# A change to a kernel

A Trainium2 kernel in raw Bass for eight cores. Each change is traced through the code before it is run; then its result is given, and at the end why.

## The inputs

From the reference program:

~~~python
D_MODEL = 1024
BATCH = 1
SEQ = 256
DEPTH = 1
PLE_DIM = 256
MOBA_HEADS = 8
MOBA_HEAD_DIM = 64
MOBA_BLOCK = 256
MOBA_TOPK = 3
MOBA_Q_CHUNK = 32
ROPE_THETA = 500000.0
PARTIAL_ROT = MOBA_HEAD_DIM // 4
MOBA_W = MOBA_HEADS * MOBA_HEAD_DIM
MLA_HEADS = 8
MLA_Q_LORA = 512
MLA_KV_LORA = 256
MLA_NOPE = 64
MLA_ROPE = 32
MLA_V = 64
MLA_QK = MLA_NOPE + MLA_ROPE
MLA_ROPE_THETA = 10000.0
ATTN_Q_BLOCK = 128
PEER_HEADS = 8
PEER_N_KEYS = 128
PEER_N_EXPERTS = PEER_N_KEYS * PEER_N_KEYS
PEER_KEY_DIM = 256
PEER_TOPK = 16
PEER_TOKEN_CHUNK = 128
N_BRANCH = 2
IN_SPLITS = [MOBA_W, 2 * MOBA_W, 3 * MOBA_W, 3 * MOBA_W + MLA_Q_LORA,
             3 * MOBA_W + MLA_Q_LORA + MLA_KV_LORA,
             3 * MOBA_W + MLA_Q_LORA + MLA_KV_LORA + MLA_ROPE,
             3 * MOBA_W + MLA_Q_LORA + MLA_KV_LORA + MLA_ROPE + D_MODEL]
IN_COLS = 3 * MOBA_W + MLA_Q_LORA + MLA_KV_LORA + MLA_ROPE + N_BRANCH * D_MODEL
DEEPNORM_ALPHA = (2.0 * DEPTH) ** 0.25
NEG_INF = -1e30
def setup_inputs(seed: int = 0) -> dict:
    key = jax.random.key(seed)
    ks = jax.random.split(key, 24)
    f32 = jnp.float32
    L, D = DEPTH, D_MODEL
    def nrm(k, shape, scale):
        return jax.random.normal(k, shape, f32) * scale
    return {
        "x": nrm(ks[0], (BATCH, SEQ, D), 1.0),
        "p": nrm(ks[1], (DEPTH, BATCH, SEQ, PLE_DIM), 1.0),
        "w_in": nrm(ks[2], (L, D, IN_COLS), D ** -0.5),
        "b_gates": nrm(ks[3], (L, N_BRANCH, D), 0.02),
        "mla_q_norm": 1.0 + nrm(ks[4], (L, MLA_Q_LORA), 0.02),
        "w_q_up": nrm(ks[5], (L, MLA_Q_LORA, MLA_HEADS * MLA_QK), MLA_Q_LORA ** -0.5),
        "mla_kv_norm": 1.0 + nrm(ks[6], (L, MLA_KV_LORA), 0.02),
        "w_kv_up": nrm(ks[7], (L, MLA_KV_LORA, MLA_HEADS * (MLA_NOPE + MLA_V)), MLA_KV_LORA ** -0.5),
        "w_branch_moba": nrm(ks[8], (L, MOBA_W, D), MOBA_W ** -0.5),
        "w_branch_mla": nrm(ks[9], (L, MLA_HEADS * MLA_V, D), (MLA_HEADS * MLA_V) ** -0.5),
        "w_out": nrm(ks[10], (L, D, D), D ** -0.5 * DEEPNORM_BETA),
        "ln1_g": 1.0 + nrm(ks[11], (L, D), 0.02),
        "ln1_b": nrm(ks[12], (L, D), 0.02),
        "peer_w_q": nrm(ks[13], (L, D, PEER_HEADS * PEER_KEY_DIM), D ** -0.5),
        "peer_sub_keys": nrm(ks[14], (L, PEER_HEADS, 2, PEER_N_KEYS, PEER_KEY_DIM // 2), (PEER_KEY_DIM // 2) ** -0.5),
        "peer_u": nrm(ks[15], (L, PEER_N_EXPERTS, D), D ** -0.5),
        "peer_v": nrm(ks[16], (L, PEER_N_EXPERTS, D), DEEPNORM_BETA),
        "w_ple_proj": nrm(ks[17], (L, PLE_DIM, D), PLE_DIM ** -0.5 * DEEPNORM_BETA),
        "w_ple_gate": nrm(ks[18], (L, D, D), D ** -0.5),
        "b_ple_gate": nrm(ks[19], (L, D), 0.02),
        "ln2_g": 1.0 + nrm(ks[20], (L, D), 0.02),
        "ln2_b": nrm(ks[21], (L, D), 0.02),
    }
def setup_inputs(seed=0):
    import zlib
    import numpy as np
    out = dict(_drawn_inputs(seed))
    spreads = {}
    factors = {'b_gates': 8.0,
     'mla_q_norm': 7.383,
     'mla_kv_norm': 5.68,
     'b_ple_gate': 30.446,
     'ln2_g': 8.792,
     'ln2_b': 8.126}
    for name, (base, spread) in spreads.items():
        noise = np.random.default_rng([zlib.crc32(name.encode()), seed]).standard_normal(out[name].shape)
        drawn = base * np.exp(spread * noise) if base else spread * noise
        out[name] = __import__('jax').numpy.asarray(drawn.astype(out[name].dtype))
    for name, factor in factors.items():
        out[name] = (out[name] * factor).astype(out[name].dtype)
    return out
~~~

## The kernel

This version passes the check below. Parts that the changes do not touch are left out, as marked.

~~~python
from contextlib import ExitStack
import numpy as np
import concourse.bass as bass
from concourse import mybir
CORES = 8
P = 128
D = 1024
T = 256
NT = T // P
KD = D // P
TC = T // CORES
Q = P // TC
DQ = D // Q
KQ = DQ // P
H = 8
DH = 64
ROT = DH // 4
QLORA, KVLORA, ROPE = 512, 256, 32
DQK = DH + ROPE
W = H * DH
Q0, K0, V0, CQ0, CKV0 = 0, W, 2 * W, 3 * W, 3 * W + QLORA
GATE0 = CKV0 + KVLORA + ROPE
CKR = KVLORA + ROPE
KL, KK, KW = QLORA // P, KVLORA // P, W // P
PH, NK, DKH, TK = 8, 128, 128, 16
HP = 2 * PH
HQ = HP // Q
PLE = 256
KP = PLE // P
EXPERTS = NK * NK
GATHERS = PH * TK // Q
SLOTS = 8
LATE = 2
EXPERTS_FROM = (0, TK // 2, TK)
PLE_EARLY = 3
WE = 4
HALVES = 2
HC = DQ // HALVES
PROJ_BANKS = (2, 6)
ROUTE_BANKS = ((4, 5, 6), (0, 1, 3))
ALPHA = 2.0 ** 0.25
LN_EPS, RMS_EPS = 1e-5, 1e-6
NEG = -1e30
LOWEST = -3.0e38
# ... lines 45 to 47 left out
ALU = mybir.AluOpType
ACT = mybir.ActivationFunctionType
AX_X = mybir.AxisListType.X
M_ID, M_TOK, M_IOTA, M_COLS = 0, P, P + TC, P + TC + TK
HEAD = KD * (T + CKR)
C_POS, C_ROPE = 0, 1
ROPE_W = ROT + ROPE
OWN = NT
C_QN = C_ROPE + (NT + 1) * ROPE_W
C_KVN = C_QN + KL
C_P = C_KVN + KK
C_COLS = C_P + KP * TC
R_GATE, R_LN1, R_PLE, R_LN2 = 0, 2, 4, 5
ROWS = 7
R_POS, R_SEL = ROWS * DQ, ROWS * DQ + T
ROW_CHUNKS = R_SEL // 512
KB = 1024
class Steps:
    def __init__(self, sem):
        self.sem = sem
        self.n = 0
    def done(self, ins):
        ins.then_inc(self.sem, 1)
        self.n += 1
    def wait(self, eng):
        eng.wait_ge(self.sem, self.n)
def memory(nc):
    m = {}
    base = -(-nc.sbuf_base // 32) * 32
    def put(name, shape, off, dt=F32):
        m[name] = nc.alloc_sbuf_tensor_at(name, shape, dt, offset=base + off)
        return off + -(-int(np.prod(shape[1:])) * 4 // 32) * 32
    a, b, c, d = 0, 32 * KB, 64 * KB, 84 * KB
    o = put("w_k", [P, KD, W], a)
    o = put("w_v", [P, KD, W], o)
    assert o <= b
    put("w_br", [P, 2 * KW, D], a)
    put("pwq1", [P, KD, D], a)
    o = put("w_q", [P, KD, W], b)
    o = put("w_cq", [P, KD, QLORA], o)
    assert o <= c
    put("w_gate1", [P, KD, D], b)
    put("pwq0", [P, KD, D], b)
    o = put("w_q_up", [P, KL, H * DQK], c)
    o = put("w_kv_up", [P, KK, 2 * W], o)
    assert o <= d
    o = put("subk", [P, HP, NK], c)
    put("w_ple_proj", [P, HALVES * KP, Q * HC], o)
    put("w_gate0", [P, KD, D], d)
    put("w_out", [P, KD, D], d)
    put("w_ple_gate", [P, KD, D], d)
    for s in range(SLOTS):
        half = SLOTS // 2
        put(f"uv{s}", [P, 2 * D], (b if s < half else a) + s % half * 2 * D * 4)
    o = put("made", [P, M_COLS], d + 32 * KB)
    o = put("steps", [P, P], o, I32)
    o = put("turns", [P, TC], o, I32)
    o = put("count", [P, TK], o, I32)
    o = put("rows", [P, ROWS, DQ], o)
    o = put("mask", [P, T], o)
    o = put("x_own", [P, DQ], o)
# ... lines 109 to 166 left out
    o = put("yT", [P, 2, P], o)
    o = put("sig", [P, 2, DQ], o)
    o = put("mergedT", [P, KQ, P], o)
    o = put("z", [P, DQ], o)
    o = put("h", [P, DQ], o)
    o = put("hT", [P, KQ, P], o)
    assert base + o <= nc.sbuf_usable_end, (base + o, nc.sbuf_usable_end)
    head = m["head"][:, 0:HEAD].rearrange("p (k d) -> p k d", k=KD)
    m["xT"], m["w_ckv"], m["consts"] = head[:, :, 0:T], head[:, :, T:T + CKR], m["head"][:, HEAD:HEAD + C_COLS]
    return m
WIDE = ("w_k", "w_q", "w_v", "w_cq", "w_gate0", "w_gate1", "w_br", "w_out", "pwq0", "pwq1")
BLOCKS = ("w_ple_gate", "w_ple_proj")
GAP = 1024
HEAD_PARTS = (0, HEAD // 2, HEAD + C_COLS)
PIECES = {"head": 2, "rows4": 1, "w_k": 2, "w_q": 1, "w_v": 2, "w_cq": 1, "w_kv_up": 1, "w_q_up": 1,
          "w_gate0": 1, "w_gate1": 1, "w_br": 2, "w_out": 4, "subk": 1, "pwq0": 4, "pwq1": 4, "w_ple_gate": KD,
          "w_ple_proj": HALVES * KP}
SIGNALS = (
    "rows_full rows_ready x_own_full x_own_ready ckv_full k_full q_full cq_full cq_mean_full v_full ckvT_full krT_full kT_full qT_full cqT_full qup_full knT_full "
    "vm_full gate_full qmT_full scores_full probsT_full y_full yT_full branch_full mergedT_full mix_full mean_full "
    "var_full hT_full hrep_full pq_full pqT_full sims_full proj_full rT_full logits_full mean2_full var2_full "
    "ckv_squared cq_squared k_copied q_copied cq_copied krT_ready kT_ready qz_ready v_ready knT_ready vm_ready "
    "qm_split sig_ready probs_ready probsT_ready yT_ready mergedT_ready hT_ready hrep_ready pq_ready pqT_ready "
    "ckv_root cq_root std_ready std2_ready centred bias2_ready gate_exp gelu_ready ple_sig rT_even rT_odd "
    "zeroed steps_made consts_made ckv_ready k_roped q_roped ckvT_ready cqT_ready qm_roped nmax_ready gate_biased y_ready merged_ready "
    "mean_part var_part h_ready experts_ready gate_in dot_ready diag_ready r_ready mean2_part var2_part out_ready "
    "late_experts_ready out_written values_done dve_step").split()
def rope(nc, dve, dv, src, dst, tmp, table, heads, rot, done):
    half = rot // 2
    cos = table[:, 0:half].unsqueeze(1).to_broadcast([P, heads, half])
    sin = table[:, half:rot].unsqueeze(1).to_broadcast([P, heads, half])
    a, b = (tmp[:, i, 0:heads * rot].rearrange("p (h d) -> p h d", d=rot) for i in range(2))
    for part in (slice(0, half), slice(half, rot)):
        dv.done(nc.vector.tensor_tensor(a[:, :, part], src[:, :, part], cos, ALU.mult))
    dv.done(nc.vector.scalar_tensor_tensor(out=b[:, :, 0:half], in0=src[:, :, half:rot], scalar=-1.0, in1=sin, op0=ALU.mult,
                                           op1=ALU.mult))
    dv.done(nc.vector.tensor_tensor(b[:, :, half:rot], src[:, :, 0:half], sin, ALU.mult))
    dv.wait(dve)
    done.done(nc.vector.tensor_tensor(dst, a, b, ALU.add))
    done.wait(dve)
def program(nc, io):
# ... lines 208 to 211 left out
    pT = m["consts"][:, C_P:C_P + KP * TC].rearrange("p (k t) -> p k t", k=KP)
    rows, small = m["rows"], m["small"]
    ss, rs = small[:, 0:NT], small[:, NT:2 * NT]
    cq_ss, cq_rs = small[:, 4:5], small[:, 5:6]
# ... lines 216 to 220 left out
    with ExitStack() as ctx:
        ps = [ctx.enter_context(nc.psum_tensor(f"bank{b}", [P, 512], F32)) for b in range(8)]
        s = {n: ctx.enter_context(nc.semaphore(n)) for n in SIGNALS}
        loaded = {n: [ctx.enter_context(nc.semaphore(f"{n}_piece{i}_in")) for i in range(count)] for n, count in PIECES.items()}
        v_in = [ctx.enter_context(nc.semaphore(f"late_v{i}_in")) for i in range(LATE)]
        uv_in = [ctx.enter_context(nc.semaphore(f"uv_slot{i}_in")) for i in range(SLOTS)]
        block = ctx.enter_context(nc.Block())
        def tile(bank, c, a, b):
            return ps[bank][c * TC:(c + 1) * TC, a:b]
        def cut(x, c):
            return x[:, c * TC:(c + 1) * TC]
        def arrived(eng, name, k=0):
            steps = m[name].shape[1] // PIECES[name]
            if k % steps == 0:
                eng.wait_ge(loaded[name][k // steps], 16)
        @block.sync
        def _(sp):
            def load(name, pieces=None):
                steps = m[name].shape[1] // PIECES[name]
                for i in range(PIECES[name]) if pieces is None else pieces:
                    k = slice(i * steps, (i + 1) * steps)
                    sp.dma_start(m[name][:, k], io[name][:, k]).then_inc(loaded[name][i], 16)
            for i in range(PIECES["head"]):
                part = slice(HEAD_PARTS[i], HEAD_PARTS[i + 1])
                sp.dma_start(m["head"][:, part], io["head"][:, part]).then_inc(loaded["head"][i], 16)
            for name in ("rows4", "w_k", "w_q", "w_cq", "w_v", "w_kv_up", "w_q_up", "w_gate0"):
                load(name)
            sp.wait_ge(s["cq_full"], 1)
            load("w_gate1")
            sp.wait_ge(s["v_full"], 1)
            load("w_br")
            sp.wait_ge(s["gate_full"], 1)
            load("w_out")
            sp.wait_ge(s["gate_full"], 2)
            load("pwq0")
            sp.wait_ge(s["qup_full"], 1)
            sp.wait_ge(s["vm_full"], NT)
            load("subk")
            sp.wait_ge(s["branch_full"], 2)
            load("pwq1")
            sp.wait_ge(s["mix_full"], 1)
            load("w_ple_gate", range(PLE_EARLY))
            sp.wait_ge(s["out_ready"], 1)
            sp.dma_start(io["out"], m["y_out"][:]).then_inc(s["out_written"], 16)
            sp.wait_ge(s["out_written"], 16)
        @block.gpsimd
        def _(pool):
            def gather(dst, table, index, arrived):
                pool.indirect_dma_start(out=dst, out_offset=None, in_=table, in_offset=bass.IndirectOffsetOnAxis(ap=index, axis=0)
                                        ).then_inc(arrived, 16)
            nc.gpsimd.iota(m["steps"][:], pattern=[[-1, P]], base=0, channel_multiplier=1)
            nc.gpsimd.iota(m["count"][:], pattern=[[1, TK]], base=0, channel_multiplier=0).then_inc(s["steps_made"], 1)
            for g in range(GATHERS - LATE):
                if g in EXPERTS_FROM:
                    pool.wait_ge(s["experts_ready"], EXPERTS_FROM.index(g) + 1)
                if g >= SLOTS:
                    pool.wait_ge(s["values_done"], g - SLOTS + 1)
                else:
                    pool.wait_ge(s["pq_full"], g // (SLOTS // 2) + 1)
                gather(m[f"uv{g % SLOTS}"][:], io["uv"], m["expert"][:, g:g + 1], uv_in[g % SLOTS])
            halves = io["uv"].rearrange("e (w d) -> (e w) d", w=2)
            pool.wait_ge(s["late_experts_ready"], 1)
            for w in range(2):
                for i in range(LATE):
                    g = GATHERS - LATE + i
                    pool.wait_ge(s["values_done"], g - SLOTS + 1)
                    gather(m[f"uv{g % SLOTS}"][:, w * D:(w + 1) * D], halves, m["half_row"][:, w, i:i + 1],
                           (uv_in[g % SLOTS], v_in[i])[w])
            for k in range(PLE_EARLY, KD):
                pool.dma_start(m["w_ple_gate"][:, k], io["w_ple_gate"][:, k]).then_inc(loaded["w_ple_gate"][k], 16)
            for k in range(HALVES * KP):
                pool.dma_start(m["w_ple_proj"][:, k], io["w_ple_proj"][:, k]).then_inc(loaded["w_ple_proj"][k], 16)
        @block.tensor
        def _(pe):
            def all_tokens(name, bank, full):
                cols = m[name].shape[2]
                for k in range(KD):
                    arrived(pe, name, k)
                    for n in range(NT):
                        last = nc.tensor.matmul(ps[bank + n][:, 0:cols], m["xT"][:, k, n * P:(n + 1) * P],
                                                m[name][:, k, :], start=(k == 0), stop=(k == KD - 1))
                last.then_inc(full, 1)
            def quartered(bank, at, cols, stationary, name, first=True, begin=0, steps=None):
                steps = m[name].shape[1] if steps is None else steps
                for k in range(steps):
                    arrived(pe, name, begin + k)
                    for c in range(Q):
                        last = nc.tensor.matmul(tile(bank, c, at, at + cols), stationary(k),
                                                m[name][:, begin + k, c * cols:(c + 1) * cols],
                                                start=(first and k == 0), stop=(k == steps - 1))
                return last
            def turn(bank, at, x, width=P):
                return nc.tensor.transpose(ps[bank][0:width, at:at + P], x, ident)
            own = lambda k: m["xT"][:, k, 0:TC]
            of = lambda x: lambda k: cut(m[x][:, k % KQ, :], k // KQ)
            for k in range(KD):
                if k % (KD // PIECES["head"]) == 0:
                    pe.wait_ge(loaded["head"][k // (KD // PIECES["head"])], 16)
                for n in range(NT):
                    last = nc.tensor.matmul(ps[n][:, 0:CKR], m["xT"][:, k, n * P:(n + 1) * P], m["w_ckv"][:, k, :],
                                            start=(k == 0), stop=(k == KD - 1))
            last.then_inc(s["ckv_full"], 1)
            arrived(pe, "rows4")
            for i in range(ROW_CHUNKS):
                nc.tensor.matmul(ps[4 + i][:, :], m["rows4"][:, R_SEL:R_SEL + P], m["rows4"][:, i * 512:(i + 1) * 512],
                                 start=True, stop=True).then_inc(s["rows_full"], 1)
            all_tokens("w_k", 2, s["k_full"])
            pe.wait_ge(s["consts_made"], 1)
            for k in range(KD):
                c, i = divmod(k, KQ)
                last = nc.tensor.matmul(tile(7, c, i * P, (i + 1) * P), own(k), ident, start=True, stop=True)
            last.then_inc(s["x_own_full"], 1)
            pe.wait_ge(s["ckv_ready"], NT)
            for k in range(KK):
                for n in range(NT):
                    last = turn(0, (k * NT + n) * P, m["ckv"][:, n, k * P:(k + 1) * P])
            last.then_inc(s["ckvT_full"], 1)
            for n in range(NT):
                last = turn(1, n * P, m["ckv"][:, n, KVLORA:CKR], ROPE)
            last.then_inc(s["krT_full"], 1)
            quartered(6, 0, P, own, "w_q").then_inc(s["q_full"], 1)
            pe.wait_ge(s["x_own_ready"], 1)
            quartered(7, 0, P, own, "w_cq").then_inc(s["cq_full"], 1)
            for n in range(NT):
                pe.wait_ge(s["k_roped"], n + 1)
                for c in range(KW):
                    last = turn(2 + n, c * P, m["k"][:, n, c * P:(c + 1) * P])
                last.then_inc(s["kT_full"], 1)
            pe.wait_ge(s["cq_copied"], 1)
            turn(7, P, m["cq"][:]).then_inc(s["cqT_full"], 1)
            pe.wait_ge(s["q_roped"], 1)
            turn(6, P, m["q"][:]).then_inc(s["qT_full"], 1)
            all_tokens("w_v", 4, s["v_full"])
            pe.wait_ge(s["kT_ready"], NT)
            pe.wait_ge(s["cq_squared"], 1)
            nc.tensor.matmul(ps[3][:, 0:1], m["avg"][:], cq_ss, start=True, stop=True).then_inc(s["cq_mean_full"], 1)
            arrived(pe, "w_kv_up")
            pe.wait_ge(s["ckvT_ready"], 1)
            pe.wait_ge(s["krT_ready"], 1)
            for c in range(KW):
                for k in range(KK):
                    last = nc.tensor.matmul(ps[c // 2][:, c % 2 * T:(c % 2 + 1) * T],
                                            m["w_kv_up"][:, k, c * P:(c + 1) * P], m["ckvT"][:, k, :],
                                            start=(k == 0), stop=(k == KK - 1))
                if c % 2:
                    last.then_inc(s["knT_full"], 1)
            pe.wait_ge(s["cq_root"], 1)
            for n in range(NT):
                for k in range(KK):
                    last = nc.tensor.matmul(ps[2 + n][:, 0:W], m["ckvT"][:, k, n * P:(n + 1) * P],
                                            m["w_kv_up"][:, k, W:2 * W], start=(k == 0), stop=(k == KK - 1))
                last.then_inc(s["vm_full"], 1)
            pe.wait_ge(s["cqT_ready"], 1)
            quartered(7, 2 * P, 2 * DQK, lambda k: cut(m["cqT"], k), "w_q_up").then_inc(s["qup_full"], 1)
            pe.wait_ge(s["qz_ready"], 1)
            pe.wait_ge(s["v_ready"], NT)
            for e in range(2):
                for c in range(Q):
                    last = nc.tensor.matmul(tile(4, c, e * T, (e + 1) * T), cut(m["qz"][:, e, :], c), m["kT"][:, c, :],
                                            start=True, stop=True)
            last.then_inc(s["scores_full"], 1)
            pe.wait_ge(s["vm_ready"], NT)
            quartered(2, 0, DQ, own, "w_gate0").then_inc(s["gate_full"], 1)
            pe.wait_ge(s["qm_roped"], 2)
            turn(7, 0, m["qm"][:, 0:P])
            for e in range(2):
                last = turn(7, (1 + e) * P, m["qm"][:, P + e * ROPE:P + (e + 1) * ROPE], ROPE)
            last.then_inc(s["qmT_full"], 1)
            pe.wait_ge(s["qm_split"], 1)
            pe.wait_ge(s["knT_ready"], 2)
            for e in range(2):
                for c in range(Q):
                    nc.tensor.matmul(tile(5, c, e * T, (e + 1) * T), cut(m["qnz"][:, e, :], c), m["knT"][:, c, :],
                                     start=True, stop=False)
                    last = nc.tensor.matmul(tile(5, c, e * T, (e + 1) * T), cut(m["qrT"][:, e, :], c), m["krT"][:],
                                            start=False, stop=True)
            last.then_inc(s["scores_full"], 1)
            for b in range(2):
                pe.wait_ge(s["probs_ready"], 2 * b + 2)
                for e in range(2):
                    for n in range(NT):
                        last = turn(6 + b, (e * NT + n) * P, m["probs"][:, 2 * b + e, n * P:(n + 1) * P])
                last.then_inc(s["probsT_full"], 1)
            quartered(3, 0, DQ, own, "w_gate1").then_inc(s["gate_full"], 1)
            for b, values in enumerate(("v", "vm")):
                pe.wait_ge(s["probsT_ready"], b + 1)
                for e in range(2):
                    for n in range(NT):
                        for c in range(Q):
                            h = 2 * c + e
                            last = nc.tensor.matmul(tile(b, c, e * DH, (e + 1) * DH), cut(m["probsT"][:, 2 * b + e, n, :], c),
                                                    m[values][:, n, h * DH:(h + 1) * DH], start=(n == 0), stop=(n == NT - 1))
                last.then_inc(s["y_full"], 1)
            for b in range(2):
                pe.wait_ge(s["y_ready"], 2 * b + 2)
                turn(b, P, m["y"][:, b, :]).then_inc(s["yT_full"], 1)
            for b in range(2):
                pe.wait_ge(s["yT_ready"], b + 1)
                quartered(4 + b, 0, DQ, lambda k: cut(m["yT"][:, b, :], k), "w_br", begin=b * KW, steps=KW).then_inc(s["branch_full"], 1)
            pe.wait_ge(s["merged_ready"], 1)
            for i in range(KQ):
                last = turn(6, i * P, m["z"][:, i * P:(i + 1) * P])
            last.then_inc(s["mergedT_full"], 1)
            pe.wait_ge(s["mergedT_ready"], 1)
            quartered(7, 0, DQ, of("mergedT"), "w_out").then_inc(s["mix_full"], 1)
            pe.wait_ge(s["mean_part"], 1)
            nc.tensor.matmul(ps[0][:, 0:1], m["avg"][:], sums[:, 0:1], start=True, stop=True).then_inc(s["mean_full"], 1)
            pe.wait_ge(s["var_part"], 1)
            nc.tensor.matmul(ps[0][:, 2:3], m["avg"][:], squares[:, 0:1], start=True, stop=True).then_inc(s["var_full"], 1)
            pe.wait_ge(s["h_ready"], 1)
            for i in range(KQ):
                last = turn(1, i * P, m["h"][:, i * P:(i + 1) * P])
            last.then_inc(s["hT_full"], 1)
            def repeat(c):
                nc.tensor.matmul(ps[(2, 7)[c // 2]][:, c % 2 * DQ:(c % 2 + 1) * DQ], m["select"][:, c].rearrange("p j t -> p (j t)"),
                                 m["h"][:], start=True, stop=True).then_inc(s["hrep_full"], 1)
            repeat(0)
            pe.wait_ge(s["hT_ready"], 1)
            for e, (pq, turned, sims) in enumerate(ROUTE_BANKS):
                quartered(pq, 0, 2 * DKH, of("hT"), f"pwq{e}").then_inc(s["pq_full"], 1)
                pe.wait_ge(s["pq_ready"], e + 1)
                for i in range(2):
# ... lines 443 to 448 left out
                for i in range(2):
                    for c in range(Q):
                        last = nc.tensor.matmul(tile(sims, c, i * NK, (i + 1) * NK), cut(m["pqT"][:, 2 * e + i, :], c),
                                                m["subk"][:, HQ * c + 2 * e + i, :], start=True, stop=True)
                last.then_inc(s["sims_full"], 1)
                if e == 0:
                    repeat(2)
                    repeat(3)
            for c in range(Q):
                nc.tensor.matmul(tile(4, c, 0, DQ), cut(ident, c), rows[:, R_PLE, :], start=True, stop=False)
            for g in range(GATHERS):
                pe.wait_ge(s["diag_ready"], g + 1)
# ... lines 461 to 471 left out
            pe.wait_ge(s["rT_odd"], 1)
            quartered(4, 0, DQ, of("rT"), "w_ple_gate", first=False).then_inc(s["logits_full"], 1)
            for i in range(HALVES):
                for k in range(KP):
# ... lines 476 to 481 left out
            for i in range(HALVES):
                first, final = i == 0, i == HALVES - 1
                pe.wait_ge(s["mean2_part"], i + 1)
                mean = nc.tensor.matmul(ps[0][:, 0:1], m["avg"][:], sums2[:, i:i + 1], start=first, stop=final)
                if final:
                    mean.then_inc(s["mean2_full"], 1)
                pe.wait_ge(s["var2_part"], i + 1)
                square = nc.tensor.matmul(ps[3][:, 0:1], m["avg"][:], squares2[:, i:i + 1], start=first, stop=final)
            square.then_inc(s["var2_full"], 1)
        @block.scalar
        def _(act):
            def copy(dst, src):
                return nc.scalar.activation(dst, src, ACT.Copy)
            def spread(i, z, centred, var_part, var_full, std_ready):
                nc.scalar.activation(warm[:, 0:1], ident[:, 0:1], ACT.Sqrt)
                act.wait_ge(centred, 1)
                nc.scalar.activation(m["squared"][:], z, ACT.Square, accum_out=squares[:, i:i + 1]).then_inc(var_part, 1)
                act.wait_ge(var_full, 1)
                nc.scalar.activation(root[:, i:i + 1], ps[0][:, 2:3], ACT.Sqrt, bias=ln_eps).then_inc(std_ready, 1)
            act.wait_ge(s["ckv_full"], 1)
            for n in range(NT):
                nc.scalar.activation(m["sig"][:, n, :], ps[n][:, 0:KVLORA], ACT.Square,
                                     accum_out=ss[:, n:n + 1]).then_inc(s["ckv_squared"], 1)
            act.wait_ge(s["zeroed"], 1)
            act.wait_ge(s["ckv_squared"], NT)
            nc.scalar.activation(rs, ss, ACT.Sqrt, bias=rms_eps, scale=1.0 / KVLORA).then_inc(s["ckv_root"], 1)
            for i in range(ROW_CHUNKS):
                act.wait_ge(s["rows_full"], i + 1)
                chunk = rows[:].rearrange("p r d -> p (r d)")[:, i * 512:min((i + 1) * 512, ROWS * DQ)]
                copy(chunk, ps[4 + i][:, 0:chunk.shape[1]]).then_inc(s["rows_ready"], 1)
            act.wait_ge(s["k_full"], 1)
# ... lines 513 to 528 left out
            for e in range(2):
                r = slice(e * DH, (e + 1) * DH)
                last = copy(m["qz"][r, e, :], ps[6][r, P:2 * P])
            last.then_inc(s["qz_ready"], 1)
            act.wait_ge(s["v_full"], 1)
            for n in range(NT):
# ... lines 535 to 540 left out
            for n in range(NT):
                act.wait_ge(s["vm_full"], n + 1)
                copy(m["vm"][:, n, :], ps[2 + n][:, 0:W]).then_inc(s["vm_ready"], 1)
            act.wait_ge(s["qmT_full"], 1)
            for e in range(2):
# ... lines 546 to 558 left out
            for b in range(2):
                act.wait_ge(s["gate_biased"], b + 1)
                nc.scalar.activation(m["sig"][:, b, :], m["sig"][:, b, :], ACT.Sigmoid).then_inc(s["sig_ready"], 1)
            act.wait_ge(s["mergedT_full"], 1)
            copy(m["mergedT"][:].rearrange("p i t -> p (i t)"), ps[6][:, 0:DQ]).then_inc(s["mergedT_ready"], 1)
# ... lines 564 to 597 left out
        def _(dve):
            dv = Steps(s["dve_step"])
            ckv_ready, k_roped, q_roped, qm_roped = (Steps(x) for x in (s["ckv_ready"], s["k_roped"], s["q_roped"], s["qm_roped"]))
            def table(which, rot):
                o = C_ROPE + which * ROPE_W + (0 if rot == ROT else ROT)
                return m["consts"][:, o:o + rot]
            def scale_and_shift(i, z, gain, std_ready, out, done):
                dv.done(nc.vector.tensor_tensor(out, z, rows[:, gain, :], ALU.mult))
                dve.wait_ge(std_ready, 1)
                dv.done(nc.vector.reciprocal(root[:, i:i + 1], root[:, i:i + 1]))
                dv.wait(dve)
                nc.vector.scalar_tensor_tensor(out=out, in0=out, scalar=root[:, i:i + 1], in1=rows[:, gain + 1, :],
                                               op0=ALU.mult, op1=ALU.add).then_inc(done, 1)
            nc.vector.memset(rms_eps, RMS_EPS)
            nc.vector.memset(ln_eps, LN_EPS)
# ... lines 613 to 615 left out
            dve.wait_ge(s["steps_made"], 1)
            dv.done(nc.vector.tensor_scalar(ident, m["steps"][:], 0, None, ALU.is_equal))
            dv.done(nc.vector.tensor_copy(iota16, m["count"][:]))
            dv.done(nc.vector.tensor_scalar(m["turns"][:], m["steps"][:, 0:TC], TC - 1, None, ALU.bitwise_and))
            dv.wait(dve)
            dv.done(nc.vector.tensor_scalar(tok, m["turns"][:], 0, None, ALU.is_equal))
            dv.wait(dve)
            nc.vector.tensor_copy(m["select"][:], ident.rearrange("p (c t) -> p c t", c=Q).unsqueeze(2).to_broadcast([P, Q, Q, TC]))
            nc.vector.tensor_scalar(m["avg"][:].rearrange("p (j t) -> p j t", j=Q), tok.unsqueeze(1).to_broadcast([P, Q, TC]),
                                    1.0 / D, None, ALU.mult)
            dve.wait_ge(loaded["head"][1], 16)
            dve.wait_ge(s["rows_ready"], ROW_CHUNKS)
# ... lines 628 to 632 left out
            for n in range(NT):
                dv.done(nc.vector.tensor_scalar(m["ckv"][:, n, 0:KVLORA], ps[n][:, 0:KVLORA], rs[:, n:n + 1], None, ALU.mult))
                rope(nc, dve, dv, ps[n][:, KVLORA:CKR].unsqueeze(1), m["ckv"][:, n, KVLORA:CKR].unsqueeze(1), m["rope_tmp"],
                     table(n, ROPE), 1, ROPE, ckv_ready)
# ... lines 637 to 639 left out
                rope(nc, dve, dv, x, x, m["rope_tmp"], table(n, ROT), H, ROT, k_roped)
            dve.wait_ge(s["ckvT_full"], 1)
            nc.vector.tensor_tensor(m["ckvT"][:], ps[0][:, :].rearrange("p (k t) -> p k t", t=T),
                                    m["consts"][:, C_KVN:C_KVN + KK].unsqueeze(2).to_broadcast([P, KK, T]),
                                    ALU.mult).then_inc(s["ckvT_ready"], 1)
            dve.wait_ge(s["q_copied"], 1)
            x = m["q"][:].rearrange("p (h d) -> p h d", d=DH)[:, :, 0:ROT]
            rope(nc, dve, dv, x, x, m["rope_tmp"], table(OWN, ROT), 2, ROT, q_roped)
            dve.wait_ge(s["cq_root"], 1)
            dv.done(nc.vector.reciprocal(cq_rs, cq_rs))
            dve.wait_ge(s["cqT_full"], 1)
            nc.vector.tensor_tensor(m["cqT"][:].rearrange("p (c t) -> p c t", c=Q),
                                    ps[7][:, P:2 * P].rearrange("p (c t) -> p c t", c=Q),
                                    m["consts"][:, C_QN:C_QN + KL].unsqueeze(2).to_broadcast([P, KL, TC]),
                                    ALU.mult).then_inc(s["cqT_ready"], 1)
            dv.wait(dve)
            dve.wait_ge(s["qup_full"], 1)
            qm_roped.done(nc.vector.tensor_scalar(m["qm"][:], ps[7][:, 2 * P:2 * P + 2 * DQK], cq_rs, None, ALU.mult))
            qm_roped.wait(dve)
            x = m["qm"][:, P:2 * DQK].rearrange("p (e d) -> p e d", e=2)
            rope(nc, dve, dv, x, x, m["rope_tmp"], table(OWN, ROPE), 2, ROPE, qm_roped)
            for i in range(4):
                b, e = divmod(i, 2)
                dve.wait_ge(s["scores_full"], b + 1)
                dv.done(nc.vector.tensor_tensor_reduce(
                    out=m["probs"][:, i, :], in0=ps[4 + b][:, e * T:(e + 1) * T], in1=m["mask"][:],
                    scale=(DH ** -0.5, DQK ** -0.5)[b], scalar=LOWEST, op0=ALU.add, op1=ALU.max, accum_out=mx[:, i:i + 1]))
                dv.wait(dve)
                nc.vector.tensor_scalar(nmx[:, i:i + 1], mx[:, i:i + 1], -1.0, None, ALU.mult).then_inc(s["nmax_ready"], 1)
            dve.wait_ge(s["gate_full"], 1)
            nc.vector.tensor_tensor(m["sig"][:, 0, :], ps[2][:, 0:DQ], rows[:, R_GATE, :], ALU.add).then_inc(s["gate_biased"], 1)
            dve.wait_ge(s["probs_ready"], 4)
            dv.done(nc.vector.reciprocal(rden, den))
            dv.wait(dve)
            for b in range(2):
                dve.wait_ge(s["y_full"], b + 1)
                for e in range(2):
                    i = 2 * b + e
                    nc.vector.tensor_scalar(m["y"][:, b, e * DH:(e + 1) * DH], ps[b][:, e * DH:(e + 1) * DH],
                                            rden[:, i:i + 1], None, ALU.mult).then_inc(s["y_ready"], 1)
            dve.wait_ge(s["gate_full"], 2)
            nc.vector.tensor_tensor(m["sig"][:, 1, :], ps[3][:, 0:DQ], rows[:, R_GATE + 1, :], ALU.add).then_inc(s["gate_biased"], 1)
            for b in range(2):
                dve.wait_ge(s["sig_ready"], b + 1)
                dve.wait_ge(s["branch_full"], b + 1)
                dv.done(nc.vector.tensor_tensor(m["sig"][:, b, :], ps[4 + b][:, 0:DQ], m["sig"][:, b, :], ALU.mult))
            dv.wait(dve)
            nc.vector.tensor_tensor(m["z"][:], m["sig"][:, 0, :], m["sig"][:, 1, :], ALU.add).then_inc(s["merged_ready"], 1)
            dve.wait_ge(s["mix_full"], 1)
            nc.vector.scalar_tensor_tensor(out=m["z"][:], in0=m["x_own"][:], scalar=ALPHA, in1=ps[7][:, 0:DQ], op0=ALU.mult,
                                           op1=ALU.add, accum_out=sums[:, 0:1]).then_inc(s["mean_part"], 1)
            dve.wait_ge(s["mean_full"], 1)
            nc.vector.tensor_scalar(m["z"][:], m["z"][:], ps[0][:, 0:1], None, ALU.subtract).then_inc(s["centred"], 1)
            dve.wait_ge(s["centred"], 1)
            scale_and_shift(0, m["z"][:], R_LN1, s["std_ready"], m["h"][:], s["h_ready"])
# ... lines 695 to 708 left out
            def name_experts(e, lo, hi):
                n, these = hi - lo, slice(lo, hi)
                dv.done(nc.vector.tensor_scalar(m["bab"][:, e, 0, these], m["bpos"][:, e, these], 4, None, ALU.logical_shift_right))
                dv.done(nc.vector.tensor_scalar(m["bab"][:, e, 1, these], m["bpos"][:, e, these], TK - 1, None, ALU.bitwise_and))
                dv.wait(dve)
                dv.done(nc.vector.tensor_copy(m["babf"][:, e, :, these], m["bab"][:, e, :, these]))
# ... lines 715 to 721 left out
                dv.wait(dve)
                dv.done(nc.vector.tensor_reduce(m["key"][:, e, :, these], eq, AX_X, ALU.add))
                dv.wait(dve)
                nc.vector.scalar_tensor_tensor(out=m["expert"][:, e * TK + lo:e * TK + hi], in0=m["key"][:, e, 0, these],
                                               scalar=float(NK), in1=m["key"][:, e, 1, these], op0=ALU.mult,
                                               op1=ALU.add).then_inc(s["experts_ready"], 1)
            for e in range(2):
                dve.wait_ge(s["sims_full"], e + 1)
# ... lines 730 to 734 left out
                dv.done(nc.vector.tensor_tensor(m["cand"][:, e, :].rearrange("p (a b) -> p a b", a=TK),
                                                m["topv"][:, 2 * e, :].unsqueeze(2).to_broadcast(grid),
                                                m["topv"][:, 2 * e + 1, :].unsqueeze(1).to_broadcast(grid), ALU.add))
                dv.wait(dve)
                cand, cand2, best, bpos = m["cand"][:, e, :], m["cand2"][:, e, :], m["best"][:, e, :], m["bpos"][:, e, :]
# ... lines 740 to 754 left out
            dv.done(nc.vector.scalar_tensor_tensor(out=m["expert_last"][:], in0=m["key"][:, 1, 0, last], scalar=float(NK),
                                                   in1=m["key"][:, 1, 1, last], op0=ALU.mult, op1=ALU.add))
            dv.wait(dve)
            dv.done(nc.vector.tensor_scalar(m["half_row"][:, 0, :], m["expert_last"][:], 2.0, None, ALU.mult))
            nc.vector.tensor_scalar(m["half_row"][:, 1, :], m["expert_last"][:], 2.0, 1.0, ALU.mult,
                                    ALU.add).then_inc(s["late_experts_ready"], 1)
            nc.vector.tensor_scalar(nbest, m["best"][:, :, 0], -1.0, None, ALU.mult).then_inc(s["gate_in"], 1)
            dve.wait_ge(s["gate_exp"], 1)
            dv.done(nc.vector.reciprocal(inverse, total))
            dv.wait(dve)
            for e in range(2):
                dv.done(nc.vector.tensor_scalar(m["gates"][:, e * TK:(e + 1) * TK], m["ex"][:, e, :], inverse[:, e:e + 1],
                                                None, ALU.mult))
            dv.wait(dve)
            def diagonal(g):
                dve.wait_ge(s["gelu_ready"], g + 1)
                if g >= WE:
                    dve.wait_ge(s["values_done"], g - WE + 1)
                nc.vector.tensor_scalar(m["w_diag"][:, g % WE, :], tok, m["act_gelu"][:, g:g + 1], m["gates"][:, g:g + 1],
                                        ALU.mult, ALU.mult).then_inc(s["diag_ready"], 1)
# ... lines 775 to 786 left out
            nc.vector.scalar_tensor_tensor(out=m["r"][:], in0=m["h"][:], scalar=ALPHA, in1=ps[7][:, 0:DQ],
                                           op0=ALU.mult, op1=ALU.add).then_inc(s["r_ready"], 1)
            dve.wait_ge(s["rT_full"], 2)
            nc.vector.tensor_copy(m["rT"][:, 1, :], ps[5][:, 0:P]).then_inc(s["rT_odd"], 1)
            dve.wait_ge(s["ple_sig"], 1)
            dve.wait_ge(s["r_ready"], 1)
            for i in range(HALVES):
# ... lines 794 to 797 left out
                nc.vector.scalar_tensor_tensor(out=m["z2"][:, half], in0=m["z2"][:, half], scalar=1.0, in1=m["r"][:, half],
                                               op0=ALU.mult, op1=ALU.add, accum_out=sums2[:, i:i + 1]).then_inc(s["mean2_part"], 1)
            dve.wait_ge(s["mean2_full"], 1)
            dv.done(nc.vector.tensor_scalar(mean_neg, ps[0][:, 0:1], -1.0, None, ALU.mult))
            dv.wait(dve)
            nc.vector.scalar_tensor_tensor(out=var_bias, in0=ps[0][:, 0:1], scalar=mean_neg, in1=ln_eps, op0=ALU.mult,
                                           op1=ALU.add).then_inc(s["bias2_ready"], 1)
            dve.wait_ge(s["mean2_part"], HALVES)
            dv.done(nc.vector.scalar_tensor_tensor(out=m["y_out"][:], in0=m["z2"][:], scalar=ps[0][:, 0:1], in1=rows[:, R_LN2, :],
                                                   op0=ALU.subtract, op1=ALU.mult))
            dve.wait_ge(s["std2_ready"], 1)
            dv.done(nc.vector.reciprocal(root[:, 1:2], root[:, 1:2]))
            dv.wait(dve)
            nc.vector.scalar_tensor_tensor(out=m["y_out"][:], in0=m["y_out"][:], scalar=root[:, 1:2], in1=rows[:, R_LN2 + 1, :],
                                           op0=ALU.mult, op1=ALU.add).then_inc(s["out_ready"], 1)
def token_order(core):
    return np.roll(np.arange(T), -core * TC)
def constants(core):
    c = np.zeros((P, C_P), np.float32)
    order = token_order(core)
    own = np.tile(order[:TC], Q)
    c[:, C_POS] = own
    for n, pos in enumerate([order[:P], order[P:], own]):
        o = C_ROPE + n * ROPE_W
        for rot, theta in ((ROT, 500000.0), (ROPE, 10000.0)):
            inv = np.power(np.float32(theta), -np.arange(0, rot, 2, dtype=np.float32) / np.float32(rot))
            ang = pos.astype(np.float32)[:, None] * inv[None, :].astype(np.float32)
            cos, sin = np.cos(ang), np.sin(ang)
            c[:, o:o + rot] = np.concatenate([cos, sin], axis=1)
            o += rot
    return c
def kernel(**inputs):
# ... lines 830 to 832 left out
    def tall(w):
        return w.reshape(-1, P, w.shape[1]).transpose(1, 0, 2)
# ... lines 835 to 837 left out
    kv_up = i["w_kv_up"][0].reshape(KVLORA, H, 2, DH).transpose(0, 2, 1, 3)
    pwq = tall(i["peer_w_q"][0]).reshape(P, KD, Q, 2, 2 * DKH)
    ple_proj = tall(i["w_ple_proj"][0]).reshape(P, KP, Q, HALVES, HC).transpose(0, 3, 1, 2, 4)
    row = [i["b_gates"][0][0], i["b_gates"][0][1]] + [i[n][0] for n in ("ln1_g", "ln1_b", "b_ple_gate", "ln2_g", "ln2_b")]
# ... lines 842 to 859 left out
    rows = np.stack(row).reshape(ROWS, Q, DQ).transpose(1, 0, 2).reshape(Q, ROWS * DQ)
# ... lines 861 to 869 left out
    for core in range(CORES):
# ... lines 871 to 874 left out
        own = {"head": np.concatenate([head, const, tall(i["p"][0, 0][t].T).reshape(P, KP * TC)], axis=1),
               "rows4": np.concatenate([rows, np.tile(token_order(core).astype(np.float32), (Q, 1)), groups], axis=1)}
# ... lines 877 to 879 left out
    for name, a in feeds[0].items():
# ... lines 881 to 883 left out
        ap = nc.dram_tensor(name, a.shape, mybir.dt.from_np(a.dtype), kind="ExternalInput").ap()
# ... lines 885 to 889 left out
    io["out"] = nc.dram_tensor("out_dram", (P, DQ), F32, kind="ExternalOutput").ap()
# ... lines 891 to 895 left out
~~~

## The check

Each version is built for the chip and then run in the instruction-level simulator with its race detector on. The run must end, and the outputs must be finite and agree with the reference within bounds. A version can fail by a data race, a semaphore race, a deadlock, NaN or inf, wrong values, a read of memory that it has not written, or a refusal by the build. The simulator fills memory that was never written with NaN and refuses most reads of bytes that still belong to an earlier tile.

## Change 1, to the kernel above

~~~diff
--- before.py
+++ after.py
@@ -251,11 +251,11 @@
             load("w_br")
             sp.wait_ge(s["gate_full"], 1)
             load("w_out")
-            sp.wait_ge(s["gate_full"], 2)
-            load("pwq0")
             sp.wait_ge(s["qup_full"], 1)
             sp.wait_ge(s["vm_full"], NT)
             load("subk")
+            sp.wait_ge(s["gate_full"], 2)
+            load("pwq0")
             sp.wait_ge(s["branch_full"], 2)
             load("pwq1")
             sp.wait_ge(s["mix_full"], 1)
@@ -300,14 +300,14 @@
                         last = nc.tensor.matmul(ps[bank + n][:, 0:cols], m["xT"][:, k, n * P:(n + 1) * P],
                                                 m[name][:, k, :], start=(k == 0), stop=(k == KD - 1))
                 last.then_inc(full, 1)
-            def quartered(bank, at, cols, stationary, name, first=True, begin=0, steps=None):
+            def quartered(bank, at, cols, stationary, name, first=True, begin=0, steps=None, final=True):
                 steps = m[name].shape[1] if steps is None else steps
                 for k in range(steps):
                     arrived(pe, name, begin + k)
                     for c in range(Q):
                         last = nc.tensor.matmul(tile(bank, c, at, at + cols), stationary(k),
                                                 m[name][:, begin + k, c * cols:(c + 1) * cols],
-                                                start=(first and k == 0), stop=(k == steps - 1))
+                                                start=(first and k == 0), stop=(final and k == steps - 1))
                 return last
             def turn(bank, at, x, width=P):
                 return nc.tensor.transpose(ps[bank][0:width, at:at + P], x, ident)
@@ -351,6 +351,7 @@
             pe.wait_ge(s["q_roped"], 1)
             turn(6, P, m["q"][:]).then_inc(s["qT_full"], 1)
             all_tokens("w_v", 4, s["v_full"])
+            quartered(6, 2 * P, DQ, own, "w_gate0").then_inc(s["gate_full"], 1)
             pe.wait_ge(s["kT_ready"], NT)
             pe.wait_ge(s["cq_squared"], 1)
             nc.tensor.matmul(ps[3][:, 0:1], m["avg"][:], cq_ss, start=True, stop=True).then_inc(s["cq_mean_full"], 1)
@@ -379,13 +380,13 @@
                     last = nc.tensor.matmul(tile(4, c, e * T, (e + 1) * T), cut(m["qz"][:, e, :], c), m["kT"][:, c, :],
                                             start=True, stop=True)
             last.then_inc(s["scores_full"], 1)
-            pe.wait_ge(s["vm_ready"], NT)
-            quartered(2, 0, DQ, own, "w_gate0").then_inc(s["gate_full"], 1)
             pe.wait_ge(s["qm_roped"], 2)
             turn(7, 0, m["qm"][:, 0:P])
             for e in range(2):
                 last = turn(7, (1 + e) * P, m["qm"][:, P + e * ROPE:P + (e + 1) * ROPE], ROPE)
             last.then_inc(s["qmT_full"], 1)
+            pe.wait_ge(s["vm_ready"], NT)
+            quartered(3, 0, DQ, own, "w_gate1", steps=KD // 2, final=False)
             pe.wait_ge(s["qm_split"], 1)
             pe.wait_ge(s["knT_ready"], 2)
             for e in range(2):
@@ -395,13 +396,15 @@
                     last = nc.tensor.matmul(tile(5, c, e * T, (e + 1) * T), cut(m["qrT"][:, e, :], c), m["krT"][:],
                                             start=False, stop=True)
             last.then_inc(s["scores_full"], 1)
+            quartered(3, 0, DQ, lambda k: own(KD // 2 + k), "w_gate1", first=False, begin=KD // 2,
+                      steps=KD // 2).then_inc(s["gate_full"], 1)
+            pe.wait_ge(s["gate_biased"], 1)
             for b in range(2):
                 pe.wait_ge(s["probs_ready"], 2 * b + 2)
                 for e in range(2):
                     for n in range(NT):
                         last = turn(6 + b, (e * NT + n) * P, m["probs"][:, 2 * b + e, n * P:(n + 1) * P])
                 last.then_inc(s["probsT_full"], 1)
-            quartered(3, 0, DQ, own, "w_gate1").then_inc(s["gate_full"], 1)
             for b, values in enumerate(("v", "vm")):
                 pe.wait_ge(s["probsT_ready"], b + 1)
                 for e in range(2):
@@ -658,6 +661,8 @@
             qm_roped.wait(dve)
             x = m["qm"][:, P:2 * DQK].rearrange("p (e d) -> p e d", e=2)
             rope(nc, dve, dv, x, x, m["rope_tmp"], table(OWN, ROPE), 2, ROPE, qm_roped)
+            dve.wait_ge(s["gate_full"], 1)
+            nc.vector.tensor_tensor(m["sig"][:, 0, :], ps[6][:, 2 * P:2 * P + DQ], rows[:, R_GATE, :], ALU.add).then_inc(s["gate_biased"], 1)
             for i in range(4):
                 b, e = divmod(i, 2)
                 dve.wait_ge(s["scores_full"], b + 1)
@@ -666,8 +671,6 @@
                     scale=(DH ** -0.5, DQK ** -0.5)[b], scalar=LOWEST, op0=ALU.add, op1=ALU.max, accum_out=mx[:, i:i + 1]))
                 dv.wait(dve)
                 nc.vector.tensor_scalar(nmx[:, i:i + 1], mx[:, i:i + 1], -1.0, None, ALU.mult).then_inc(s["nmax_ready"], 1)
-            dve.wait_ge(s["gate_full"], 1)
-            nc.vector.tensor_tensor(m["sig"][:, 0, :], ps[2][:, 0:DQ], rows[:, R_GATE, :], ALU.add).then_inc(s["gate_biased"], 1)
             dve.wait_ge(s["probs_ready"], 4)
             dv.done(nc.vector.reciprocal(rden, den))
             dv.wait(dve)
~~~

### Trace

1. The hunks, in diff order.
 - SP: the `gate_full >= 2` wait and `load("pwq0")` move behind `load("subk")`.
 - `quartered` gains `final`, which only affects `stop`.
 - PE: gate 0 moves from bank 2, columns 0:256, to bank 6, columns 256:512, directly after `all_tokens("w_v", 4, ...)`.
 - PE: the `vm_ready` wait moves behind the `qmT_full` transposes, and the first half of gate 1 follows it into bank 3.
 - PE: the second half of gate 1 and `wait_ge(s["gate_biased"], 1)` now precede the probability transposes, and the old gate 1 call goes.
 - DVE: the gate 0 bias add moves before the score loop and reads `ps[6][:, 2 * P:2 * P + DQ]`. The old add and its wait go.

2. SP loads. `w_out` overwrites `w_gate0` at d. It waits `gate_full >= 1`, and that increment sits on the last gate 0 matmul. `subk` covers `w_q_up` and `w_kv_up` at c, and still waits `qup_full` and `vm_full >= 2`. `pwq0` overwrites `w_gate1` at b, behind `gate_full >= 2`, which is now the end of the second half. Gate 1 needs `w_gate1`, which is loaded after `cq_full`, earlier on PE. All three overwrites stay ordered.

3. Is the split of gate 1 arithmetically whole? `KD = 8`, so the first call runs k = 0..3 with `own(k)`, start at k = 0 and stop never. The second has `begin=4` and runs k = 0..3 with `own(4 + k)` and weights 4..7. `first=False` means no start, and stop comes at k = 3. `arrived` has 8/1 = 8 steps: k = 0 waits for 16, and k = 4..7 wait for nothing but come later on PE. Matmuls between the halves go to bank 5, so no start clears bank 3's bits. Terms 0..7 are each added once.

4. Is bank 3 free for gate 1? Earlier contents were `vm` for n = 1, read by ACT, and `vm_ready >= 2` stands before the first half. The `cq_mean` column was read before `cq_root`, which PE waited on. DVE reads it at `gate_full >= 2`. Closed.

5. The `qmT` transposes lose the preceding `vm_ready` wait. They write bank 7, columns 0:384. DVE's `qup` read finished before `qm_roped >= 2`, its `cqT` read before `cqT_ready`, and ACT's `cq` copy before `cq_copied`. `vm_ready` concerned banks 2 and 3 only.

6. Operands of the new gate 0: `Q = 4`, `DQ = 256`. `tile(6, c, 256, 512)` is 32 partitions by 256 fp32, ending exactly at the bank's 512. The stationary is `xT[:, k, 0:32]`, the moving operand `w_gate0[:, k, c*256:(c+1)*256]`. Its load is in SP's first list with no semaphore before it. Legal and loaded.

7. Who else uses bank 6 at that point? PE wrote q into columns 0:128. Then it ran `pe.wait_ge(s["q_roped"], 1)` and `turn(6, P, m["q"][:]).then_inc(s["qT_full"], 1)`, columns 128:256. ACT reads them by `last = copy(m["qz"][r, e, :], ps[6][r, P:2 * P])`: e = 0 reads partitions 0..63, e = 1 reads 64..127, and then comes `last.then_inc(s["qz_ready"], 1)`. The copies need the transpose result, so they lie after `qT_full`.

8. Does PE wait for those copies before writing bank 6 again? After `qT_full`, PE runs `w_v` into banks 4 and 5: k = 0 waits piece 0 and k = 4 waits piece 1, both loads independent of ACT. Then gate 0, k = 0, waits `w_gate0`, another unconditional load. `pe.wait_ge(s["qz_ready"], 1)` comes much later, before the first scores. The `kT_ready` and `cq_squared` waits also stand after gate 0. No left-out ACT line can supply an order, since PE waits on no ACT or DVE event between the two.

9. Do disjoint columns close it? The bytes differ: 128:256 read, 256:512 written. But PSUM in the Trainium skill says that two engines on one bank and 32-partition quadrant must be kept apart whatever the columns, and that a colliding read can return wrong data. Gate 0's c = 0..3 cover all four quadrants, and ACT reads all four. `start=True` clears bits only, so the transposed q is not itself altered. The conflict is PE writing against ACT reading in one bank.

10. Could time hide it? The 16 `w_v` matmuls usually give ACT room. That is a schedule, not an order. The surrounding code separates engines by bank: `PROJ_BANKS = (2, 6)` holds two halves that would fit one bank, and the last normalisation puts the mean in bank 0 and the squares in bank 3. Before the change, the next write to bank 6 was the transpose of the probabilities, after `qz_ready`. The missing order remains.

11. The other end of gate 0. DVE reads bank 6 after `gate_full >= 1`, and PE next writes it in `turn(6, ...)` for b = 0, covering columns 0:512. The added `wait_ge(s["gate_biased"], 1)` puts DVE's read first. Count: DVE raises `gate_biased` to 1 before the scores and to 2 at gate 1. ACT's b + 1 waits still match.

12. Is `sig[:, 0]` free for the earlier bias write? ACT's printed scratch use, the ckv squares, ends at `ckv_squared`. DVE has since passed `cq_root`, which follows it. ACT lines 546 to 558 are left out, so any use there is not judged.

13. Could the new waits form a cycle? DVE waits for gate 0 after `qm_roped`. PE issues gate 0 before `cq_mean` and needs only loads. PE's `gate_biased` wait needs DVE work that does not need the second scores. PE's `vm_ready` wait needs ACT copies of finished banks. No cycle.

14. Weighing. Loads, accumulation, counts and bank 3 hold, and `gate_biased` closes the later use of bank 6. The open place is PE's gate 0 write to bank 6 against ACT's `qz` copy, unordered in all quadrants. A detector judging ordering per bank would report it. One that looks only at overlapping bytes or actual overlap in time would likely see nothing, and the values would then be right. The forecast is a data race as a PSUM bank conflict, with real uncertainty from the disjoint columns and the long `w_v` stretch.

Verdict before the run: it fails with a data race (chance of passing: 42 in 100).

### Result

The version failed with a data race.

~~~text
PsumBankConflict: PSUM bank conflict (core 0): PE WRITE(bank6) and the earlier Activation READ(bank6) both use PSUM bank 6, partitions 0-31, and nothing orders them: the earlier instruction is Activation instruction #17 and engine PE is only synchronized with Activation instructions through #14.
Prior Instruction I-1137 : ACT Activation wait:S[qT_full]>=1 out=[dt.float32@qz_117_set:[[256, 64], [1, 128]]] in=[dt.float32@bank6_set+128:[[512, 64], [1, 128]], 0, 1, 0] func=ActivationFunctionType.Copy 
Current Instruction I-495 :  PE Matmult wait:S[w_gate0_piece0_in]>=16 out=[dt.float32@bank6_set+256:[[512, 32], [1, 256]]] in=[dt.float32@w_gate0_61_set:[[8192, 128], [1, 256]], dt.float32@head_82_set:[[4567, 128], [1, 32]]] start_tensor_calc=True stop_tensor_calc=False tile_size=(128, 32) tile_position=(0, 0) 
~~~

## Trying a fix

Steps 7 to 9 found this fault: PE's I-495 is gate 0's first write to bank 6, Activation's #17 (I-1137) the `qz` read, and PE is synchronized only through #14. A `qz_ready` wait is needed; after the `cq_mean` matmul it cannot withhold `cq_mean_full`.

~~~diff
--- before.py
+++ after.py
@@ -352,8 +352,9 @@
             turn(6, P, m["q"][:]).then_inc(s["qT_full"], 1)
             all_tokens("w_v", 4, s["v_full"])
-            quartered(6, 2 * P, DQ, own, "w_gate0").then_inc(s["gate_full"], 1)
             pe.wait_ge(s["kT_ready"], NT)
             pe.wait_ge(s["cq_squared"], 1)
             nc.tensor.matmul(ps[3][:, 0:1], m["avg"][:], cq_ss, start=True, stop=True).then_inc(s["cq_mean_full"], 1)
+            pe.wait_ge(s["qz_ready"], 1)
+            quartered(6, 2 * P, DQ, own, "w_gate0").then_inc(s["gate_full"], 1)
             arrived(pe, "w_kv_up")
             pe.wait_ge(s["ckvT_ready"], 1)
~~~

`qz_ready` follows both ACT copies, so all four quadrants are free before gate 0 writes. Gate 0 still precedes the key and value projections, and its counts are unchanged. The wait would deadlock only if left-out ACT lines needed a later PE result before the `qz` copies; the printed order makes that unlikely. Any other fault in the moved gate 1 or the early `sig` write could still show. Chance of passing: 86 in 100.

The patched version passed the check.

The pass confirms that gate 0 after `qz_ready` meets the check and that this order does not deadlock; the patched version was not run on a chip. The patch cures the fault. It gives up the overlap of gate 0 with the `qz` copies, and also puts gate 0 behind `kT_ready` and `cq_squared`, which bank 6 does not need. The wait alone, at gate 0's old line, is another place, judged against left-out ACT lines.

## Why change 1 failed

The deciding rule, from the Trainium skill's PSUM page, is that two engines on one bank and 32-partition quadrant must be ordered even at disjoint columns. Before the change, `pe.wait_ge(s["qz_ready"], 1)` stood ahead of PE's next write to the bank. On a chip, an actual overlap raises `PSUM_COLLISION` and can give wrong data in `qz`. Whether the `w_v` matmuls always leave time for the copies is not run.

The trace in hindsight. The forecast of a data race was right. Steps 7 to 9 decided it and hold. In step 10 the count of 16 `w_v` matmuls holds, since `all_tokens` loops `KD` = 8 by `NT` = 2, and two halves of `HC` = 128 columns would fit one bank of 512. The lines that use `PROJ_BANKS` are left out, so the reading that the banks were chosen to keep engines apart was an inference.

Step 2 is wrong that `subk` covers both `w_q_up` and `w_kv_up`. `subk` takes 16 by 128 fp32, 8 KiB per partition, and `w_q_up` takes 12 KiB from the same start, so `subk` lies within `w_q_up`. It is `w_ple_proj`, placed after `subk`, that reaches `w_kv_up`. The order that step 2 gives for the `subk` load still holds.

Step 12 left lines 546 to 558 unjudged; the patched version keeps the early `sig` write, so the check accepts it. The result also settles step 14's doubt: between two engines in PSUM the checker judges order by bank and partitions, not by overlapping bytes.

To carry over. When a matmul moves to free columns of a PSUM bank, list every other engine's access to that bank and quadrant, and find what orders each one before or after the matmul's new place.
